# A change to a kernel

A Trainium2 kernel in Tile for eight cores. Each change is traced through the code before it is run; then its result is given, and at the end why.

## The inputs

From the reference program:

~~~python
D_MODEL = 1024
BATCH = 1
SEQ = 2048
DEPTH = 1
HEAD_DIM = 64
D_MIX = D_MODEL
D_ATTN = D_MIX // 2
D_SGU = D_MIX - D_ATTN
N_ATTN_HEADS = D_ATTN // HEAD_DIM
N_SGU_GROUPS = D_SGU // HEAD_DIM
SGU_GROUP_DIM = D_SGU // N_SGU_GROUPS
D_IN_PROJ = 3 * D_ATTN + 2 * D_SGU
DILATED_BRANCHES = ((128, 1), (512, 4), (2048, 16))
SGU_CHUNK = 128
D_FF = 4 * D_MODEL
N_REL_BUCKETS = 32
REL_MAX_DISTANCE = 1024
RMS_EPS = 1e-6
LN_EPS = 1e-5
NEG_INF = -1e30
kernel_name = "hymba_dilated_attn_gmlp_sandwich"
_drawn_inputs = setup_float32
def setup_float32(seed: int = 0) -> dict:
    key = jax.random.key(0)
    ks = jax.random.split(key, 16)
    f32 = jnp.float32
    def nrm(k, shape, scale):
        return jax.random.normal(k, shape, f32) * scale
    def gain(k, shape):
        return 1.0 + 0.05 * jax.random.normal(k, shape, f32)
    return {
        "x": jax.random.normal(ks[0], (BATCH, SEQ, D_MODEL), f32),
        "g_pre_mix": gain(ks[1], (DEPTH, D_MODEL)),
        "w_in": nrm(ks[2], (DEPTH, D_MODEL, D_IN_PROJ), D_MODEL ** -0.5),
        "sgu_ln_g": gain(ks[3], (DEPTH, D_SGU)),
        "sgu_ln_b": nrm(ks[4], (DEPTH, D_SGU), 0.02),
        "sgu_w": nrm(ks[5], (DEPTH, N_SGU_GROUPS, SGU_CHUNK, SGU_CHUNK), SGU_CHUNK ** -0.5),
        "sgu_b": gain(ks[6], (DEPTH, N_SGU_GROUPS, SGU_CHUNK)),
        "w_out": nrm(ks[7], (DEPTH, D_MIX, D_MODEL), D_MIX ** -0.5),
        "g_post_mix": gain(ks[8], (DEPTH, D_MODEL)),
        "g_pre_ffn": gain(ks[9], (DEPTH, D_MODEL)),
        "w_ff1": nrm(ks[10], (DEPTH, D_MODEL, D_FF), D_MODEL ** -0.5),
        "w_ff2": nrm(ks[11], (DEPTH, D_FF, D_MODEL), D_FF ** -0.5),
        "g_post_ffn": gain(ks[12], (DEPTH, D_MODEL)),
        "rel_bias": nrm(ks[13], (N_REL_BUCKETS, N_ATTN_HEADS), 0.5),
    }
def setup_float32(seed=0):
    import zlib
    import numpy as np
    out = dict(_drawn_inputs(seed))
    spreads = {}
    factors = {'sgu_ln_b': 5.746}
    for name, (base, spread) in spreads.items():
        noise = np.random.default_rng([zlib.crc32(name.encode()), seed]).standard_normal(out[name].shape)
        drawn = base * np.exp(spread * noise) if base else spread * noise
        out[name] = __import__('jax').numpy.asarray(drawn.astype(out[name].dtype))
    for name, factor in factors.items():
        out[name] = (out[name] * factor).astype(out[name].dtype)
    return out
def setup_inputs():
    return {k: jnp.asarray(v).astype(jnp.bfloat16) for k, v in setup_float32(0).items()}
~~~

## The kernel

This version passes the check below.

~~~python
import math
import ml_dtypes
import numpy as np
import concourse.bass as bass
from concourse import mybir
from concourse.libnrt import PhysicalAddress, get_fabric
from concourse.replica_groups import logical_to_physical_core_id
BF = mybir.dt.bfloat16
F32 = mybir.dt.float32
I32 = mybir.dt.int32
AF = mybir.ActivationFunctionType
OP = mybir.AluOpType
AX = mybir.AxisListType
ET = mybir.EngineType
SYNC = mybir.DependencyInfo(mybir.DependencyClass.Sync, mybir.DependencyReason.DATA)
NOSYNC = mybir.DependencyInfo(mybir.DependencyClass.NoSync, mybir.DependencyReason.DATA)
G = [list(range(8))]
NEG = -1e30
DILS = (1, 4, 16)
VB = 384
def input_shard_spec():
    seq = ("core_a", "core_b", "hbm")
    return {"x": (None, seq, None), "rel_bias": (None, seq)}
def _bucket(rel):
    n = np.abs(rel)
    nf = np.maximum(n, 1).astype(np.float32)
    large = 8 + (np.log(nf / np.float32(8)) / np.float32(math.log(128.0)) * np.float32(8)).astype(np.int32)
    large = np.minimum(large, 15)
    return np.where(rel > 0, 16, 0) + np.where(n < 8, n, large)
def _onehot():
    oh = np.zeros((32, 2, 3, 129), np.float32)
    for b, d in enumerate(DILS):
        for s in range(2):
            oh[_bucket(np.arange(-64, 65) * (d if s else -d)), s, b, np.arange(129)] = 1.0
    return oh.reshape(32, 774).astype(ml_dtypes.bfloat16)
def kernel(tc, ins, outs):
    nc = tc.nc
    with tc.manual_schedule(engines={ET.PE, ET.SP, ET.DVE, ET.Activation, ET.Pool}):
        _body(tc, nc, ins, outs)
def _body(tc, nc, ins, outs):
    x = ins["x"][0]
    w_in = ins["w_in"][0].rearrange("(k p) c -> p k c", p=128)
    w_out = ins["w_out"][0].rearrange("(k p) c -> p k c", p=128)
    w1 = ins["w_ff1"][0].rearrange("(k p) c -> p k c", p=128)
    w2 = ins["w_ff2"][0].rearrange("(k p) c -> p k c", p=128)
    out = outs[0][0].rearrange("(r i p) c -> p i r c", p=128, i=2)
    onehot_d = nc.inline_tensor(_onehot(), name="onehot_c")
    fvec = nc.dram_tensor("fvec", [3, VB], BF)
    mscr = nc.dram_tensor("mscr", [3, 2048], F32)
    with tc.sbuf_pool(name="pers", bufs=1) as P, tc.sbuf_pool(name="wts", bufs=14) as W, \
            tc.psum_pool(name="ps", bufs=4) as PS:
        att = tc.sbuf_pool(name="att", bufs=1)
        A = att.__enter__()
        xt = P.tile([128, 2, 1024], BF, name="xt")
        graw = [P.tile([8, 128], BF, name=f"graw{z}") for z in range(2)]
        xv = x.rearrange("(i p) c -> p i c", p=128)
        nc.sync.dma_start(out=xt[:, 0, :], in_=xv[:, 0, :])
        nc.scalar.dma_start(out=graw[0][:], in_=ins["g_pre_mix"][0].rearrange("(k p) -> k p", p=128))
        ident = P.tile([128, 128], BF, name="ident")
        nc.gpsimd.memset(ident[:], 0.0)
        nc.gpsimd.affine_select(out=ident[:], in_=ident[:], compare_op=OP.not_equal, fill=1.0, base=0,
                                pattern=[[-1, 128]], channel_multiplier=1)
        nc.sync.dma_start(out=xt[:, 1, :], in_=xv[:, 1, :])
        def wtile(src, name, shape=(128, 8, 512), after=None):
            t = W.tile(list(shape), BF, name=name, tag="w")
            d = nc.sync.dma_start(out=t[:], in_=src)
            if after is not None:
                tc.add_manual_dep(d.ins, after.ins.name, SYNC, reason="pace")
            return t
        wq = W.tile([128, 8, 512], BF, name="wq", tag="w")
        for z in range(4):
            nc.sync.dma_start(out=wq[:, 2 * z:2 * z + 2, :], in_=w_in[:, 2 * z:2 * z + 2, 0:512])
        wk = W.tile([128, 8, 512], BF, name="wk", tag="w")
        for z in range(2):
            for y in range(2):
                nc.sync.dma_start(out=wk[:, 4 * y:4 * y + 4, 256 * z:256 * z + 256],
                                  in_=w_in[:, 4 * y:4 * y + 4, 512 + 256 * z:768 + 256 * z])
            if z == 0:
                nc.sync.dma_start(out=graw[1][:], in_=ins["g_pre_ffn"][0].rearrange("(k p) -> k p", p=128))
                onehot = A.tile([32, 774], BF, name="onehot", tag="vg", bufs=2)
                nc.sync.dma_start(out=onehot[:], in_=onehot_d[:, :])
                rb = P.tile([32, 1], BF, name="rb")
                nc.sync.dma_start(out=rb[:], in_=ins["rel_bias"][:, :])
                rbrow = P.tile([1, 32], BF, name="rbrow")
                nc.sync.dma_start(out=rbrow[:], in_=ins["rel_bias"][:, :].rearrange("n o -> o n"))
        wv = W.tile([128, 8, 512], BF, name="wv", tag="w")
        for z in range(2):
            nc.sync.dma_start(out=wv[:, :, 256 * z:256 * z + 256], in_=w_in[:, :, 1024 + 256 * z:1280 + 256 * z])
        mhalf = P.tile([128, 1], F32, name="mhalf")
        nc.vector.memset(mhalf[:], -0.5)
        eps = P.tile([128, 1], F32, name="eps")
        nc.vector.memset(eps[:], 1e-6)
        warm = P.tile([128, 1], F32, name="warm")
        nc.scalar.activation(warm[:], mhalf[:], AF.Gelu_apprx_tanh)
        fvs = []
        for z in range(2):
            fv = A.tile([1, 3, VB], BF, name="fv", tag="fv", bufs=2)
            nc.gpsimd.memset(fv[:], NEG)
            fvs.append(fv)
        wz = A.tile([128, 512], BF, name="wz", tag="pT", bufs=6)
        nc.vector.memset(wz[:], 0.0)
        wp = PS.tile([128, 512], F32, name="warm_ps", tag="o")
        for _ in range(5):
            nc.tensor.matmul(wp[:], wz[:, 0:128], wz[:], start=True, stop=True)
        ones = P.tile([128, 128], F32, name="ones")
        nc.gpsimd.memset(ones[:], 1.0)
        flip = P.tile([128, 128], BF, name="flip")
        nc.gpsimd.memset(flip[:], 0.0)
        nc.gpsimd.affine_select(out=flip[:], in_=flip[:], compare_op=OP.not_equal, fill=1.0, base=-127,
                                pattern=[[1, 128]], channel_multiplier=1)
        half = P.tile([128, 2], BF, name="half")
        nc.gpsimd.memset(half[:], 0.0)
        nc.gpsimd.memset(half[0:64, 0:1], 1.0)
        nc.gpsimd.memset(half[64:128, 1:2], 1.0)
        def bank(tag, name, dt=F32):
            return PS.tile([128, 512 if dt == F32 else 1024], dt, name=name, tag=tag)
        def st(name, n=1):
            return P.tile([128, n], F32, name=name, tag="small", bufs=32)
        def rstd_of(ssq, d, eps, name, scale=None):
            m = st(name + "m")
            nc.vector.tensor_scalar(m[:], ssq, 1.0 / d if scale is None else scale, eps, OP.mult, OP.add)
            r = st(name + "r")
            nc.gpsimd.tensor_tensor(r[:], m[:], mhalf[:], OP.pow)
            return r
        gT = P.tile([128, 16], F32, name="gT")
        def sumsq(src, nm, dve=False):
            sq = P.tile([128, 1024], BF, name=nm + "sq", tag="junk", bufs=2)
            ss = P.tile([128, 1], F32, name=nm + "ss")
            if dve:
                nc.vector.scalar_tensor_tensor(sq[:], src, 1.0, src, OP.mult, OP.mult, accum_out=ss[:])
            else:
                nc.scalar.activation(sq[:], src, AF.Square, accum_out=ss[:])
            return ss
        def transposed(hn, dstT, goff, nm, i, first=1, tag="b", halves=(0, 1)):
            for hf in halves:
                pt = bank(tag, nm + f"pt{hf}", BF)
                for z in range(4):
                    k = 4 * hf + z
                    nc.tensor.transpose(pt[:, z * 128:(z + 1) * 128], hn[:, k * 128:(k + 1) * 128], ident[:])
                for z in range(4):
                    k = 4 * hf + z
                    o = dstT[:, k, i * 128:(i + 1) * 128]
                    if hf == first:
                        nc.scalar.activation(o, pt[:, z * 128:(z + 1) * 128], AF.Copy, scale=gT[:, goff + k:goff + k + 1])
                    else:
                        nc.vector.tensor_scalar(o, pt[:, z * 128:(z + 1) * 128], gT[:, goff + k:goff + k + 1], None, OP.mult)
        sguT = P.tile([128, 4, 256], BF, name="sguT")
        attnT = P.tile([128, 4, 256], BF, name="attnT")
        band = P.tile([128, 3, 256], BF, name="band")
        b1 = P.tile([128, 16, 16], BF, name="b1")
        b4 = P.tile([128, 4, 64], BF, name="b4")
        b16 = P.tile([128, 128], BF, name="b16")
        if True:
            hT = A.tile([128, 8, 256], BF, name="hT")
            qk = A.tile([128, 2, 2048], BF, name="qk")
            nc.gpsimd.memset(qk[64:128, :, :], 0.0)
            def gains(z):
                t = bank("b", f"gT_ps{z}", BF)
                nc.tensor.transpose(t[:, 0:8], graw[z][:], ident[0:8, 0:8])
                nc.vector.tensor_copy(gT[:, 8 * z:8 * z + 8], t[:, 0:8])
            gains(0)
            ks = [(0, 2, 4, 6, 7), (1, 3, 5)]
            banks = ((0, 2), (1, 3, 5), (4, 6, 7))
            pts = []
            def slot(i, k):
                for e, b in enumerate(banks):
                    if k in b:
                        return pts[i][e][:, b.index(k) * 128:b.index(k) * 128 + 128]
            for i in range(2):
                pts.append([bank("oob"[e], f"n{i}pt{e}", BF) for e in range(3)])
                for k in sum(banks, ()):
                    nc.tensor.transpose(slot(i, k), xt[:, i, k * 128:(k + 1) * 128], ident[:])
                for e in range(2):
                    for k in ks[e]:
                        o, src = hT[:, k, i * 128:(i + 1) * 128], slot(i, k)
                        if e:
                            nc.scalar.activation(o, src, AF.Copy, scale=gT[:, k:k + 1])
                        else:
                            nc.vector.tensor_scalar(o, src, gT[:, k:k + 1], None, OP.mult)
            xx = [sumsq(xt[:, 0, :], "n0"), sumsq(xt[:, 1, :], "n1", dve=True)]
            rs = []
            for i in range(2):
                m = st(f"n{i}m")
                nc.vector.tensor_scalar(m[:], xx[i][:], 1.0 / 1024, 1e-6, OP.mult, OP.add)
                r = P.tile([128, 1], F32, name=f"n{i}r")
                nc.gpsimd.tensor_tensor(r[:], m[:], mhalf[:], OP.pow)
                rs.append(r)
            diag = A.tile([128, 256], F32, name="diag", tag="rc", bufs=2)
            rrow = A.tile([128, 256], F32, name="rrow")
            for i in range(2):
                nc.vector.tensor_scalar(diag[:, 128 * i:128 * i + 128], ident[:], rs[i][:], None, OP.mult)
            def row_factors():
                t = bank("o", "rrow_ps")
                nc.tensor.matmul(t[:, 0:256], ones[:], diag[:], start=True, stop=True)
                nc.scalar.activation(rrow[:], t[:, 0:256], AF.Copy)
            sqk = A.tile([64, 8, 2, 256], BF, name="sqk", tag="s8")
            sv = A.tile([64, 8, 256], BF, name="sv", tag="s4")
            vT = A.tile([64, 2048], BF, name="vT", tag="r4")
            vaug = A.tile([128, 3, 16, 128], BF, name="vaug")
            nc.gpsimd.memset(vaug[:, :, :, 64:128], 1.0)
            def proj_q():
                ts = [bank("b", f"pjq{h}") for h in range(2)]
                for k in range(8):
                    for m in range(4):
                        nc.tensor.matmul(ts[m // 2][:, m % 2 * 256:m % 2 * 256 + 256], wq[:, k, m * 128:(m + 1) * 128], hT[:, k, :],
                                         start=(k == 0 and m % 2 == 0), stop=(k == 7), skip_group_check=True)
                bias_vectors()
                row_factors()
                gains(1)
                for h in range(2):
                    evict(0, (2 * h, 2 * h + 1), ts[h])
            def proj(w, which):
                for ms in ((0, 1), (2, 3)) if which != 1 else ((0, 1), (2,), (3,)):
                    t = bank("b", f"pj{which}{ms[0]}")
                    for k0 in (0, 4):
                        for u, m in enumerate(ms):
                            for k in range(k0, k0 + 4):
                                nc.tensor.matmul(t[:, u * 256:(u + 1) * 256], w[:, k, m * 128:(m + 1) * 128], hT[:, k, :],
                                                 start=(k == 0 and u == 0), stop=(k == 7), skip_group_check=True)
                    evict(which, ms, t)
            def evict(which, ms, t):
                n = len(ms)
                for par in range(2):
                    hs = slice(2 * ms[0] + par, 2 * ms[-1] + par + 1, 2)
                    o = sqk[:, hs, which, :] if which < 2 else sv[:, hs, :]
                    ps_ = slice(64 * par, 64 * par + 64)
                    nc.vector.scalar_tensor_tensor(o, t[ps_, 0:256 * n].rearrange("p (u n) -> p u n", u=n), 0.125 if which == 0 else 1.0,
                                                   rrow[ps_, :].unsqueeze(1).broadcast_to([64, n, 256]), OP.mult, OP.mult)
            def bias_vectors():
                for z in range(2):
                    t = bank("o", f"fv_ps{z}")
                    nc.tensor.matmul(t[0:1, 0:387], rb[:], onehot[:, 387 * z:387 * z + 387], start=True, stop=True)
                    nc.vector.tensor_copy(fvs[z][:, :, 127:256], t[0:1, 0:387].rearrange("p (b n) -> p b n", b=3))
                for b in range(3):
                    a = fvs[0][0:1, b, 0:256]
                    rows = [list(z) for z in a.ap]
                    nc.gpsimd.dma_start(out=band[:, b, :], in_=bass.AP(a.tensor, a.offset, [rows[0], [1, 128], [1, 256]]))
                nc.gpsimd.dma_start(out=fvec[:, :].unsqueeze(0), in_=fvs[1][:])
            proj_q()
            proj(wk, 1)
            qkr = qk[0:64].rearrange("p i (r f) -> p i r f", r=8)
            with tc.collective(replica_groups=G, shared_outs=[qkr, vT[:]], sems=2) as cc:
                inc = cc.remote_dma_broadcast_einops(qkr, sqk[:], remote_sem=cc.sems[0],
                                                     rearrange="R p S i f -> S p i R f")
                wzv = W.tile([128, 8, 512], BF, name="wzv", tag="w")
                for z in range(2):
                    nc.sync.dma_start(out=wzv[:, 4 * z:4 * z + 4, :], in_=w_in[:, 4 * z:4 * z + 4, 2048:2560])
                wzu = W.tile([128, 8, 512], BF, name="wzu", tag="w")
                nc.sync.dma_start(out=wzu[:, :, 0:256], in_=w_in[:, :, 1536:1792])
                proj(wv, 2)
                cc.wait_inc(cc.sems[0], inc, acquire=[qkr])
                inc2 = cc.remote_dma_broadcast_einops(vT[:].rearrange("p (r f) -> p r f", r=8), sv[:],
                                                      remote_sem=cc.sems[1], rearrange="R p S f -> S p R f")
                trig = cc.last_trigger
                cc.wait_inc(cc.sems[1], inc2, acquire=[vT[:]])
            wsraw = A.tile([128, 8, 128], BF, name="wsraw")
            d = nc.sync.dma_start(out=wsraw[:], in_=ins["sgu_w"][0].rearrange("g t s -> t g s"))
            tc.add_manual_dep(d.ins, trig.ins.name, SYNC, reason="pace")
            lng = A.tile([128, 512], BF, name="lng")
            nc.sync.dma_start(out=lng[:], in_=ins["sgu_ln_g"][0].partition_broadcast(128))
            lnb = A.tile([128, 512], BF, name="lnb")
            nc.sync.dma_start(out=lnb[:], in_=ins["sgu_ln_b"][0].partition_broadcast(128))
            bst = A.tile([128, 4, 128], BF, name="bst")
            sb4 = ins["sgu_b"][0].rearrange("(p h) t -> h p t", h=2)
            for h in range(2):
                nc.sync.dma_start(out=bst[64 * h:64 * h + 64, :, :], in_=sb4[h].partition_broadcast(64))
            gpm = P.tile([128, 1024], BF, name="gpm")
            gpf = P.tile([128, 1024], BF, name="gpf")
            nc.sync.dma_start(out=wzu[:, :, 256:512], in_=w_in[:, :, 1792:2048])
            wo = [None, None]
            wo[1] = wtile(w_out[:, 4:8, :], "wo1", (128, 4, 1024))
            wo[0] = wtile(w_out[:, 0:4, :], "wo0", (128, 4, 1024))
            nc.sync.dma_start(out=gpm[:], in_=ins["g_post_mix"][0].partition_broadcast(128))
            w1t = [wtile(w1[:, :, 512 * j:512 * j + 512], f"w1_{j}") for j in range(2)]
            q, kk = qk[:, 0, :], qk[:, 1, :]
            sq = A.tile([128, 2048], BF, name="sqn", tag="s8")
            nc.scalar.activation(sq[0:64, 0:1024], q[0:64, 0:1024], AF.Square)
            nc.vector.tensor_tensor(sq[64:128, :], kk[0:64, :], kk[0:64, :], OP.mult)
            nc.vector.tensor_tensor(sq[0:64, 1024:2048], q[0:64, 1024:2048], q[0:64, 1024:2048], OP.mult)
            vn = []
            def ln_stats(i):
                bs = st(f"bs{i}", 6)
                nc.vector.bn_stats(bs[:], vgs[i][:])
                mv = st(f"mv{i}", 2)
                nc.vector.bn_aggr(mv[:], bs[:])
                lns.append((mv, rstd_of(mv[:, 1:2], 1, 1e-5, f"ln{i}")))
            def ln_apply(i):
                mv, r = lns[i]
                v = A.tile([128, 512], BF, name=f"vn{i}")
                nc.gpsimd.tensor_scalar(v[:], vgs[i][:], mv[:, 0:1], r[:], OP.subtract, OP.mult)
                nc.gpsimd.tensor_tensor(v[:], v[:], lng[:], OP.mult)
                nc.gpsimd.tensor_tensor(v[:], v[:], lnb[:], OP.add)
                vn.append(v)
            lns = []
            q16 = q.rearrange("p (a r) -> p r a", r=16)
            k16 = kk.rearrange("p (a r) -> p r a", r=16)
            k4 = kk.rearrange("p (l r) -> p r l", r=4)
            qr = q.rearrange("p (a c r) -> p r c a", c=4, r=4)
            v16 = vT[:].rearrange("p (a r) -> p r a", r=16)
            v4 = vT[:].rearrange("p (l r) -> p r l", r=4)
            v1 = vT[:].rearrange("p (j i) -> p j i", j=16)
            def vtrans(b, act=False):
                t = bank("o" if act else "b", f"vt{b}", BF)
                for j in range(16):
                    src = v1[:, j, :] if b == 0 else v16[:, j, :] if b == 2 else v4[:, j // 4, 128 * (j % 4):128 * (j % 4) + 128]
                    nc.tensor.transpose(t[:, 64 * j:64 * j + 64], src, ident[0:64, 0:64])
                o, src = vaug[:, b, :, 0:64], t[:].rearrange("p (j d) -> p j d", d=64)
                if act:
                    nc.scalar.activation(o, src, AF.Copy)
                else:
                    nc.vector.tensor_copy(o, src)
            uT = A.tile([128, 4, 256], BF, name="uT")
            vgs = []
            def zv(i):
                t = bank("b", f"zv{i}")
                for k in range(8):
                    nc.tensor.matmul(t[:], hT[:, k, i * 128:(i + 1) * 128], wzv[:, k, :], start=(k == 0), stop=(k == 7))
                vg = A.tile([128, 512], F32, name="vg", tag="vg", bufs=2)
                nc.scalar.activation(vg[:], t[:], AF.Gelu_apprx_tanh, scale=rs[i][:])
                vgs.append(vg)
            zv(0)
            t = bank("o", "bn14")
            nc.tensor.matmul(t[:], flip[:], band[:, 0:2, :], start=True, stop=True)
            t2 = bank("o", "bn16")
            nc.tensor.matmul(t2[:, 0:128], flip[:], band[:, 2, 64:192], start=True, stop=True)
            nc.scalar.activation(b1[:].rearrange("p (r c) a -> p r c a", r=4),
                                 t[:, 0:256].rearrange("p (a c r) -> p r c a", c=4, r=4), AF.Copy)
            nc.scalar.activation(b4[:], t[:, 256:512].rearrange("p (a c) -> p c a", c=4), AF.Copy)
            nc.vector.tensor_copy(b16[:], t2[:, 0:128])
            mx = P.tile([128, 2], BF, name="mxn")
            def norms():
                t = bank("b", "nrm")
                for j in range(16):
                    nc.tensor.matmul(t[:, 2 * j:2 * j + 2], sq[:, 128 * j:128 * j + 128], half[:], start=True, stop=True)
                nc.vector.tensor_reduce(mx[:], t[:, 0:32].rearrange("p (j w) -> p w j", w=2), AX.X, OP.max)
            def zu(pr, between=None):
                t = bank("b", f"zu{pr}")
                for u in range(2):
                    m = 2 * pr + u
                    for k in range(8):
                        nc.tensor.matmul(t[:, u * 256:(u + 1) * 256], wzu[:, k, m * 128:(m + 1) * 128], hT[:, k, :],
                                         start=(k == 0), stop=(k == 7))
                if between:
                    between()
                z = A.tile([128, 2, 256], F32, name="zur", tag="rc", bufs=2)
                nc.vector.tensor_tensor(z[:], t[:].rearrange("p (u n) -> p u n", u=2),
                                        rrow[:].unsqueeze(1).broadcast_to([128, 2, 256]), OP.mult)
                nc.scalar.activation(uT[:, 2 * pr:2 * pr + 2, :], z[:], AF.Gelu_apprx_tanh)
            zu(0, norms)
            ln_stats(0)
            vtrans(0)
            flag = P.tile([1, 1], I32, name="flag")
            m2 = P.tile([1, 4], F32, name="m2")
            nc.vector.tensor_reduce(m2[:, 2:3], rbrow[:], AX.X, OP.max, apply_absolute_value=True)
            t = bank("b", "nrmT", BF)
            for w in range(2):
                nc.tensor.transpose(t[0:1, 128 * w:128 * w + 128], mx[:, w:w + 1], ident[:])
            nc.vector.tensor_reduce(m2[:, 0:2], t[0:1, 0:256].rearrange("p (w n) -> p w n", w=2), AX.X, OP.max)
            nc.vector.tensor_scalar(m2[:, 3:4], m2[:, 0:1], m2[:, 1:2], 900.0, OP.mult, OP.is_gt)
            nc.vector.scalar_tensor_tensor(flag[:], m2[:, 2:3], 8.0, m2[:, 3:4], OP.is_gt, OP.max)
            zv(1)
            nc.scalar.preload_act_table_set("natural_log_exp_and_others")
            ln_apply(0)
            vtrans(1)
            vtrans(2, act=True)
            fl = nc.values_load(flag[0:1, 0:1], engines=[ET.PE, ET.DVE, ET.Pool])
            with tc.If(fl > 0):
                bn = A.tile([128, 3, 256], BF, name="bn", tag="rc", bufs=2)
                nc.gpsimd.dma_start(out=bn[:], in_=bass.AP(fvec, 0, [[1, 128], [VB, 3], [1, 256]]))
                mst = A.tile([128, 3, 16], F32, name="mst", tag="rc", bufs=2)
                q1 = q.rearrange("p (j i) -> p j i", j=16)
                q4 = q.rearrange("p (l r) -> p r l", r=4)
                def maxes(qs, ks, bias, width, o, nm):
                    t = bank("b", nm)
                    n = len(qs)
                    tv = t[:].rearrange("p (u w) -> p u w", u=n)[:, :, 0:width]
                    for u in range(n):
                        nc.tensor.matmul(tv[:, u, :], qs[u], ks[u], start=(u == 0), stop=False, skip_group_check=True)
                    for u, bt in enumerate(bias):
                        nc.tensor.matmul(tv if len(bias) == 1 else tv[:, u, :], flip[:], bt, start=False, stop=True,
                                         skip_group_check=True)
                    nc.vector.tensor_reduce(o, tv, AX.X, OP.max)
                def pairs(qv, kv, nt, b, j0):
                    L = 128 * nt
                    for j in range(1, nt - 1, 2):
                        maxes([qv(j), qv(j + 1)], [kv[:, 128 * z - 64:128 * z + 192] for z in (j, j + 1)],
                              [bn[:, b, :].unsqueeze(1).broadcast_to([128, 2, 256])], 256, mst[:, b, j0 + j:j0 + j + 2],
                              f"mp{b}_{j0}_{j}")
                    maxes([qv(0), qv(nt - 1)], [kv[:, 0:192], kv[:, L - 192:L]], [bn[:, b, 64:256], bn[:, b, 0:192]], 192,
                          mst[:, b, j0:j0 + nt:nt - 1], f"me{b}_{j0}")
                pairs(lambda j: q1[:, j, :], kk, 16, 0, 0)
                for r4 in range(4):
                    pairs(lambda j: q4[:, r4, 128 * j:128 * j + 128], k4[:, r4, :], 4, 1, 4 * r4)
                    rs = range(4 * r4, 4 * r4 + 4)
                    maxes([q16[:, r, :] for r in rs], [k16[:, r, :] for r in rs],
                          [bn[:, 2, 64:192].unsqueeze(1).broadcast_to([128, 4, 128])], 128, mst[:, 2, 4 * r4:4 * r4 + 4], f"m16_{r4}")
                wr = [mscr[0].rearrange("(j i) -> i j", j=16), mscr[1].rearrange("(j i r) -> i r j", r=4, j=4),
                      mscr[2].rearrange("(i j) -> i j", j=16)]
                for b in range(3):
                    src = mst[:, b, :] if b != 1 else mst[:, 1, :].rearrange("p (r j) -> p r j", r=4)
                    nc.gpsimd.dma_start(out=wr[b], in_=src)
                m3 = A.tile([128, 3, 128], F32, name="m3", tag="rc", bufs=2)
                for b in range(3):
                    nc.gpsimd.dma_start(out=m3[64:80, b, :], in_=mscr[b].rearrange("(a r) -> r a", r=16))
                mj = A.tile([128, 128], BF, name="mj", tag="rc", bufs=2)
                rr = slice(64, 80)
                nc.vector.tensor_tensor(m3[rr, 0], m3[rr, 0], m3[rr, 1], OP.max)
                nc.vector.tensor_tensor(mj[rr], m3[rr, 0], m3[rr, 2], OP.max)
                nc.vector.tensor_tensor(q[rr].rearrange("p (a r) -> p a r", r=16),
                                        mj[rr].unsqueeze(2).broadcast_to([16, 128, 16]),
                                        ident[rr, 64:80].unsqueeze(1).broadcast_to([16, 128, 16]), OP.mult)
                nc.vector.memset(kk[rr], -1.0)
            so = A.tile([64, 8, 256], BF, name="so", tag="s4")
            so_t = so[:].rearrange("p s (a c r) -> p r c s a", c=4, r=4)
            o_ps = [bank("o", f"o{r}") for r in range(4)]
            ov = [o[:].rearrange("p (c a) -> p c a", c=4) for o in o_ps]
            def scores(parts, n, name, dve=False):
                t = bank("b", name)
                for z, (ks, qs, c0, shp, bt) in enumerate(parts):
                    o = t[:, c0:c0 + int(np.prod(shp))]
                    if len(shp) == 2:
                        o = o.rearrange("p (c a) -> p c a", c=shp[0])
                    elif len(shp) == 3:
                        o = o.rearrange("p (r c a) -> p r c a", r=shp[0], c=shp[1])
                    nc.tensor.matmul(o, ks, qs, start=(z == 0), stop=dve, skip_group_check=True)
                for z, (ks, qs, c0, shp, bt) in enumerate(parts):
                    if bt is None:
                        continue
                    m = int(np.prod(bt.shape[1:]))
                    if not dve:
                        nc.tensor.matmul(t[:, c0:c0 + m], ident[:], bt, start=False, stop=True, skip_group_check=True)
                    else:
                        tv = t[:, c0:c0 + m].rearrange("p (u a) -> p u a", u=bt.shape[1])
                        nc.vector.tensor_tensor(tv, tv, bt, OP.add)
                p = A.tile([128, 512], BF, name="p_" + name, tag="pT", bufs=6)
                nc.scalar.activation(p[:, 0:n], t[:, 0:n], AF.Exp)
                return p
            def task1(jp):
                parts, pv, c0 = [], [], 0
                for j in (2 * jp, 2 * jp + 1):
                    lo, hi = max(0, 8 * j - 4), min(128, 8 * j + 12)
                    wl, m = lo - (8 * j - 4), hi - lo
                    parts.append((kk[:, 128 * j:128 * j + 128], qr[:, :, :, lo:hi], c0, (4, 4, m), b1[:, :, wl:wl + m]))
                    pv.append((j, lo, hi, c0, 16 * m))
                    c0 += 16 * m
                if 0 < jp < 7:
                    both = b1[:].rearrange("p c a -> p (c a)").unsqueeze(1).broadcast_to([128, 2, 256])
                    parts = [parts[0][:4] + (both,), parts[1][:4] + (None,)]
                p = scores(parts, c0, f"s1_{jp}", dve=jp in (1, 3, 5))
                def emit():
                    for j, lo, hi, s0, n in pv:
                        for r4 in range(4):
                            nc.tensor.matmul(ov[r4][:, :, lo:hi], vaug[:, 0, j, :],
                                             p[:, s0 + n // 4 * r4:s0 + n // 4 * (r4 + 1)].rearrange("p (c a) -> p c a", c=4),
                                             start=(j == 0), stop=False, skip_group_check=True)
                return emit
            def task16(r4):
                parts = [(k16[:, 4 * c + r4, :], q16[:, 4 * c + r4, :], 128 * c, (128,),
                          b16[:].unsqueeze(1).broadcast_to([128, 4, 128]) if c == 0 else None) for c in range(4)]
                p = scores(parts, 512, f"s16_{r4}", dve=True)
                def emit():
                    for c in range(4):
                        nc.tensor.matmul(o_ps[r4][:, 128 * c:128 * c + 128], vaug[:, 2, 4 * c + r4, :],
                                         p[:, 128 * c:128 * c + 128], start=False, stop=False, skip_group_check=True)
                return emit
            def task4(r4, jp):
                parts, pv, c0 = [], [], 0
                for j in (2 * jp, 2 * jp + 1):
                    lo, hi = max(0, 32 * j - 16), min(128, 32 * j + 48)
                    wl, m = lo - (32 * j - 16), hi - lo
                    parts.append((k4[:, r4, 128 * j:128 * j + 128], qr[:, r4, :, lo:hi], c0, (4, m), b4[:, :, wl:wl + m]))
                    pv.append((j, lo, hi, c0, 4 * m))
                    c0 += 4 * m
                p = scores(parts, c0, f"s4_{r4}{jp}", dve=(r4 == 0))
                def emit():
                    for j, lo, hi, s0, n in pv:
                        nc.tensor.matmul(ov[r4][:, :, lo:hi], vaug[:, 1, 4 * r4 + j, :],
                                         p[:, s0:s0 + n].rearrange("p (c a) -> p c a", c=4),
                                         start=False, stop=(j == 3), skip_group_check=True)
                    if jp == 1:
                        rc = A.tile([64, 512], F32, name=f"rc{r4}", tag="rc", bufs=2)
                        cols = [(0, 2), (2, 4)] if r4 == 3 else [(0, 4)]
                        for a, b in cols:
                            nc.scalar.activation(rc[:, 128 * a:128 * b], o_ps[r4][64:128, 128 * a:128 * b], AF.Ln)
                        for a, b in cols:
                            nc.scalar.activation(rc[:, 128 * a:128 * b], rc[:, 128 * a:128 * b], AF.Exp, scale=-1.0)
                        for a, b in cols:
                            nc.vector.tensor_tensor(so_t[:, r4, a:b], o_ps[r4][0:64, 128 * a:128 * b].rearrange("p (c s a) -> p c s a", c=b - a, s=8),
                                                    rc[:, 128 * a:128 * b].rearrange("p (c s a) -> p c s a", c=b - a, s=8), OP.mult)
                return emit
            tasks = [(task1, (jp,)) for jp in range(8)]
            for r4 in range(4):
                tasks += [(task16, (r4,)), (task4, (r4, 0)), (task4, (r4, 1))]
            tasks.insert(4, tasks.pop(8))
            mxs = A.tile([128, 4, 256], BF, name="mxs")
            def ws_transpose():
                wsT = A.tile([128, 8, 128], BF, name="wsT")
                t = bank("b", "wsT_ps", BF)
                for g in range(8):
                    nc.tensor.transpose(t[:, g * 128:(g + 1) * 128], wsraw[:, g, :], ident[:])
                nc.vector.tensor_copy(wsT[:].rearrange("p g t -> p (g t)"), t[:])
                return wsT
            def mixing(i, tag):
                ts = slice(i * 128, (i + 1) * 128)
                for pr in range(2):
                    t = bank(tag, f"mx{i}{pr}")
                    for u in range(2):
                        p = 2 * pr + u
                        nc.tensor.matmul(t[:, u * 256:(u + 1) * 256], vn[i][:, p * 128:(p + 1) * 128],
                                         wsT[:, 2 * p:2 * p + 2, :], start=True, stop=True)
                    tv = t[:].rearrange("p (u h n) -> p h u n", u=2, h=2)
                    for h in range(2):
                        hs = slice(64 * h, 64 * h + 64)
                        nc.vector.tensor_tensor(mxs[hs, 2 * pr:2 * pr + 2, ts], tv[hs, h], bst[hs, 2 * pr:2 * pr + 2, :], OP.add)
                nc.vector.tensor_tensor(sguT[:, 0:2, ts], mxs[:, 0:2, ts], uT[:, 0:2, ts], OP.mult)
            pend = []
            for n, (f, a) in enumerate(tasks):
                if n == 9:
                    ln_stats(1)
                    ln_apply(1)
                if n == 14:
                    wsT = ws_transpose()
                if n == 16:
                    mixing(0, "b")
                if n == 18:
                    mixing(1, "b")
                pend.append(f(*a))
                if n >= 3:
                    pend.pop(0)()
            for e in pend:
                e()
            ra = A.tile([64, 8, 256], BF, name="ra", tag="r4")
            with tc.collective(replica_groups=G, shared_outs=[ra[:]], sems=1) as cc:
                inc = cc.remote_dma_broadcast_einops(ra[:], so[:], remote_sem=cc.sems[0], rearrange="R p S f -> S p R f")
                trig = cc.last_trigger
                cc.wait_inc(cc.sems[0], inc, acquire=[ra[:]])
            w1t += [wtile(w1[:, :, 512 * j:512 * j + 512], f"w1_{j}", after=trig if j == 2 else None) for j in range(2, 8)]
            nc.sync.dma_start(out=gpf[:], in_=ins["g_post_ffn"][0].partition_broadcast(128))
            zu(1)
            nc.vector.tensor_tensor(sguT[:, 2:4], mxs[:, 2:4], uT[:, 2:4], OP.mult)
            nc.vector.tensor_copy(attnT[0:64], ra[:, 0:8:2, :])
            nc.vector.tensor_copy(attnT[64:128], ra[:, 1:8:2, :])
        att.__exit__(None, None, None)
        w2t = [wtile(w2[:, 4 * j:4 * j + 4, :], f"w2_{j}", (128, 4, 1024)) for j in range(8)]
        with tc.sbuf_pool(name="ffn", bufs=1, reuse_waits="tile") as F:
            x1 = F.tile([128, 2, 1024], BF, name="x1")
            h2T = F.tile([128, 8, 256], BF, name="h2T")
            def times(bank_, g, h, nm):
                y = F.tile([128, 512], BF, name=nm + "y", tag="y", bufs=4)
                nc.vector.tensor_tensor(y[:], bank_[:], g[:, 512 * h:512 * h + 512], OP.mult)
                return y
            def squares(banks, g, nm, scale=None):
                ss = st(nm + "ss", 2)
                ys = []
                for h in range(2):
                    sq = P.tile([128, 1024], BF, name=nm + "sq", tag="junk", bufs=2)
                    nc.scalar.activation(sq[:, 0:512], banks[h][:], AF.Square, accum_out=ss[:, h:h + 1])
                    if h == 0:
                        ys.append(times(banks[h], g, h, nm))
                s1 = st(nm + "s1")
                nc.vector.tensor_tensor(s1[:], ss[:, 0:1], ss[:, 1:2], OP.add)
                r = rstd_ln(s1[:], nm, 1.0 / 1024 if scale is None else scale)
                ys.append(times(banks[1], g, 1, nm))
                return r, ys
            def residual(r, ys, res, dst, nm):
                for h in range(2):
                    cs = slice(512 * h, 512 * h + 512)
                    nc.vector.scalar_tensor_tensor(dst[:, cs], ys[h][:], r[:], res[:, cs], OP.mult, OP.add)
            nc.scalar.preload_act_table_set("natural_log_exp_and_others")
            def rstd_ln(ssq, nm, scale):
                lr = st(nm + "l")
                nc.scalar.activation(lr[:], ssq, AF.Ln, scale=scale, bias=eps[:])
                r = st(nm + "r")
                nc.scalar.activation(r[:], lr[:], AF.Exp, scale=-0.5)
                return r
            mb = [[bank("b", f"mo{i}{h}") for h in range(2)] for i in range(2)]
            fhs = [F.tile([128, 32, 128], BF, name="fh", tag="fh", bufs=2) for _ in range(2)]
            def ff1(i, cs):
                for c4 in cs:
                    t = bank("b", f"f1_{i}{c4}")
                    for k0, k1 in ((0, 4), (4, 8)) if i + c4 == 0 else ((0, 8),):
                        for u in range(4):
                            for k in range(k0, k1):
                                nc.tensor.matmul(t[:, u * 128:(u + 1) * 128], w1t[c4][:, k, u * 128:(u + 1) * 128],
                                                 h2T[:, k, i * 128:(i + 1) * 128], start=(k == 0 and u == 0), stop=(k == 7),
                                                 skip_group_check=True)
                    rl = F.tile([128, 512], F32, name="rl", tag="rl", bufs=2)
                    nc.vector.tensor_scalar(rl[:], t[:], 0.0, None, OP.max)
                    nc.scalar.activation(fhs[i][:, 4 * c4:4 * c4 + 4, :].rearrange("p u n -> p (u n)"), rl[:], AF.Square)
            def post_mix(i):
                r, ys = squares(mb[i], gpm, f"pm{i}")
                residual(r, ys, xt[:, i, :], x1[:, i, :], f"pm{i}")
            def row_factor(i):
                sq = P.tile([128, 1024], BF, name=f"xq{i}", tag="junk", bufs=2)
                ss = st(f"xs{i}")
                nc.scalar.activation(sq[:], x1[:, i, :], AF.Square, accum_out=ss[:])
                m = st(f"xm{i}")
                nc.vector.tensor_scalar(m[:], ss[:], 1.0 / 1024, 1e-6, OP.mult, OP.add)
                rf = P.tile([128, 2], F32, name=f"rf{i}")
                nc.vector.reciprocal(rf[:, 0:1], m[:])
                nc.vector.scalar_tensor_tensor(rf[:, 1:2], rf[:, 0:1], 1.0 / 1024, rf[:, 0:1], OP.mult, OP.mult)
                return rf
            def mix_parts(steps):
                for i, ks, hs in steps:
                    for h in hs:
                        for k in ks:
                            src = sguT if k >= 4 else attnT
                            nc.tensor.matmul(mb[i][h][:], src[:, k % 4, i * 128:(i + 1) * 128],
                                             wo[k // 4][:, k % 4, 512 * h:512 * h + 512], start=(k == 4), stop=(k == 3))
            mix_parts([(0, (4, 5), (0, 1)), (1, (4, 5), (0, 1)), (0, (6, 7), (0, 1)), (0, (0, 1, 2, 3), (0, 1))])
            post_mix(0)
            mix_parts([(1, (6, 7), (0, 1)), (1, (0, 1, 2, 3), (0,)), (1, (0,), (1,))])
            transposed(x1[:, 0, :], h2T, 8, "m0", 0, 0, "o", (0,))
            mix_parts([(1, (1, 2), (1,))])
            transposed(x1[:, 0, :], h2T, 8, "m0", 0, 0, "o", (1,))
            mix_parts([(1, (3,), (1,))])
            post_mix(1)
            ff1(0, (0, 1))
            transposed(x1[:, 1, :], h2T, 8, "m1", 1, 0, "o")
            ff1(0, (2,))
            rfs = [row_factor(i) for i in range(2)]
            parts = [(0, 64, 2), (64, 32, 4), (96, 32, 4)]
            res, gpr, rfr, pair = [], [], [], {}
            for p, (t0, n, g) in enumerate(parts):
                w = 1024 // g
                xr = F.tile([128, w], BF, name=f"xr{p}")
                fr = F.tile([128, 2], F32, name=f"fr{p}")
                gp = F.tile([128, w], BF, name=f"gp{p}") if p < 2 else gpr[1]
                for z in range(g):
                    zs = slice(n * z, n * z + n)
                    nc.gpsimd.dma_start(out=xr[zs, :], in_=x1[t0:t0 + n, 1, w * z:w * z + w])
                    nc.gpsimd.dma_start(out=fr[zs, :], in_=rfs[1][t0:t0 + n, :])
                    if p < 2:
                        nc.gpsimd.dma_start(out=gp[zs, :], in_=ins["g_post_ffn"][0][w * z:w * z + w].partition_broadcast(n))
                res.append(xr)
                gpr.append(gp)
                rfr.append(fr)
            pair[2] = F.tile([128, 128], F32, name="pair2")
            nc.gpsimd.tensor_tensor(pair[2][:, 0:64], ident[:, 0:64], ident[:, 64:128], OP.add)
            nc.gpsimd.tensor_copy(pair[2][:, 64:128], pair[2][:, 0:64])
            pair[4] = F.tile([128, 128], F32, name="pair4")
            nc.gpsimd.tensor_tensor(pair[4][:, 0:32], pair[2][:, 0:32], pair[2][:, 32:64], OP.add)
            for z in range(1, 4):
                nc.gpsimd.tensor_copy(pair[4][:, 32 * z:32 * z + 32], pair[4][:, 0:32])
            ff1(0, range(3, 8))
            gps = F.tile([128, 1024], F32, name="gps")
            nc.vector.tensor_scalar(gps[:], gpf[:], rfs[0][:, 0:1], None, OP.mult)
            ff1(1, range(8))
            gprs = []
            for p, (t0, n, g) in enumerate(parts):
                gs = F.tile([128, 1024 // g], F32, name=f"gs{p}")
                nc.vector.tensor_scalar(gs[:], gpr[p][:], rfr[p][:, 0:1], None, OP.mult)
                gprs.append(gs)
            fab = get_fabric()
            gas = [W.tile([128, 8, 512], BF, name=f"ga{j}", tag="w") for j in range(4)]
            pieces = [[(gas[0][:], 0, 512), (gas[1][:], 512, 1024)], [(gas[2][:], 0, 512)],
                      [(gas[3][:, :, 0:256], 0, 256)], [(gas[3][:, :, 256:512], 0, 256)]]
            with tc.collective(replica_groups=G, shared_outs=[g[:] for g in gas], sems=5) as cc:
                def to_rank0(j, y2, base):
                    for arm in tc.SwitchCoreId([ET.Pool], n=128):
                        me = arm.logical % 8
                        pa = PhysicalAddress.from_phys(logical_to_physical_core_id(arm.logical - me, arm.node_id_4), node_id=arm.node_id_4)
                        m = fab.get_dma_mask(arm.pa.rid, int(arm.pa.se_id), pa.rid, int(pa.se_id))
                        for p, (dst, a, b) in enumerate(pieces[j]):
                            cc.remote_dma(dst[:, me, :], y2[:, a:b], remote_sem=cc.sems[base + p], pid=pa.pnc,
                                          routing_id=pa.rid, dma_engine_mask=m)
                    for p, (dst, a, b) in enumerate(pieces[j]):
                        for arm in tc.SwitchCoreId([ET.Pool, ET.SP], n=128):
                            if arm.logical % 8 == 0:
                                cc.wait_inc(cc.sems[base + p], 16 * 4 + 8 * 4, acquire=[dst])
                                if j == 0:
                                    nc.sync.dma_start(out=out[:, 0, :, a:b], in_=dst)
                                    continue
                                t0, n, g = parts[j - 1]
                                ob = outs[0][0].rearrange("(r i b t) (z c) -> i b z t r c", r=8, i=2, t=n, z=g)
                                for z in range(g):
                                    nc.sync.dma_start(out=ob[1, t0 // n, z], in_=dst[n * z:n * z + n])
                fb = [bank("o", f"f2_0{h}") for h in range(2)]
                for h in range(2):
                    for f in range(32):
                        nc.tensor.matmul(fb[h][:], fhs[0][:, f, :], w2t[f // 4][:, f % 4, 512 * h:512 * h + 512],
                                         start=(f == 0), stop=(f == 31))
                y2 = F.tile([128, 1024], BF, name="y2", tag="y2", bufs=1)
                rf, yf = squares(fb, gps, "pf0", rfs[0][:, 1:2])
                residual(rf, yf, x1[:, 0, :], y2[:], "pf0")
                to_rank0(0, y2, 0)
                def finish(p, fb, ss):
                    g = parts[p][2]
                    w = 1024 // g
                    sp = bank("b", f"sp{p}")
                    nc.tensor.matmul(sp[:, 0:1], pair[g][:], ss[:], start=True, stop=True)
                    y = F.tile([128, 512], BF, name=f"yb{p}", tag="y", bufs=4)
                    nc.vector.tensor_tensor(y[:, 0:w], fb[:, 0:w], gprs[p][:], OP.mult)
                    r = rstd_ln(sp[:, 0:1], f"pb{p}", rfr[p][:, 1:2])
                    y3 = F.tile([128, 512], BF, name=f"y3{p}", tag="y3", bufs=2)
                    nc.vector.scalar_tensor_tensor(y3[:, 0:w], y[:, 0:w], r[:], res[p][:], OP.mult, OP.add)
                    to_rank0(1 + p, y3, 2 + p)
                late = None
                for p, (t0, n, g) in enumerate(parts):
                    w = 1024 // g
                    fb = bank("o", f"f2_1{p}")
                    for f in range(32):
                        if f == 8 and late is not None:
                            finish(*late)
                        for z in range(g):
                            nc.tensor.matmul(fb[n * z:n * z + n, 0:w], fhs[1][:, f, t0:t0 + n],
                                             w2t[f // 4][:, f % 4, w * z:w * z + w],
                                             start=(f == 0), stop=(f == 31), skip_group_check=True)
                    ss = st(f"pb{p}")
                    sq = P.tile([128, 1024], BF, name=f"pbq{p}", tag="junk", bufs=2)
                    nc.scalar.activation(sq[:, 0:w], fb[:, 0:w], AF.Square, accum_out=ss[:])
                    late = (p, fb, ss)
                finish(*late)
~~~

## The check

Each version is built for the chip and then run in the instruction-level simulator with its race detector on. The run must end, and the outputs must be finite and agree with the reference within bounds. A version can fail by a data race, a semaphore race, a deadlock, NaN or inf, wrong values, a read of memory that it has not written, or a refusal by the build. The simulator fills memory that was never written with NaN and refuses most reads of bytes that still belong to an earlier tile. Tile gives a tile its slot at its first write; tiles of one tag take their slots in the order in which the code first writes them, while other ready work may be reordered; a deadlock over slots is found when the kernel is built.

## Change 1, to the kernel above

~~~diff
--- before.py
+++ after.py
@@ -484,9 +484,11 @@
                             nc.scalar.activation(rc[:, 128 * a:128 * b], o_ps[r4][64:128, 128 * a:128 * b], AF.Ln)
                         for a, b in cols:
                             nc.scalar.activation(rc[:, 128 * a:128 * b], rc[:, 128 * a:128 * b], AF.Exp, scale=-1.0)
-                        for a, b in cols:
-                            nc.vector.tensor_tensor(so_t[:, r4, a:b], o_ps[r4][0:64, 128 * a:128 * b].rearrange("p (c s a) -> p c s a", c=b - a, s=8),
+                        def scale():
+                            for a, b in cols:
+                                nc.vector.tensor_tensor(so_t[:, r4, a:b], o_ps[r4][0:64, 128 * a:128 * b].rearrange("p (c s a) -> p c s a", c=b - a, s=8),
                                                     rc[:, 128 * a:128 * b].rearrange("p (c s a) -> p c s a", c=b - a, s=8), OP.mult)
+                        return scale
                 return emit
             tasks = [(task1, (jp,)) for jp in range(8)]
             for r4 in range(4):
@@ -513,22 +515,29 @@
                         hs = slice(64 * h, 64 * h + 64)
                         nc.vector.tensor_tensor(mxs[hs, 2 * pr:2 * pr + 2, ts], tv[hs, h], bst[hs, 2 * pr:2 * pr + 2, :], OP.add)
                 nc.vector.tensor_tensor(sguT[:, 0:2, ts], mxs[:, 0:2, ts], uT[:, 0:2, ts], OP.mult)
-            pend = []
+            pend, late = [], None
             for n, (f, a) in enumerate(tasks):
                 if n == 9:
                     ln_stats(1)
                     ln_apply(1)
-                if n == 14:
+                if n == 10:
                     wsT = ws_transpose()
-                if n == 16:
+                if n == 12:
                     mixing(0, "b")
-                if n == 18:
+                if n == 17:
                     mixing(1, "b")
                 pend.append(f(*a))
+                if late:
+                    late()
+                    late = None
                 if n >= 3:
-                    pend.pop(0)()
+                    late = pend.pop(0)()
+            if late:
+                late()
             for e in pend:
-                e()
+                late = e()
+                if late:
+                    late()
             ra = A.tile([64, 8, 256], BF, name="ra", tag="r4")
             with tc.collective(replica_groups=G, shared_outs=[ra[:]], sems=1) as cc:
                 inc = cc.remote_dma_broadcast_einops(ra[:], so[:], remote_sem=cc.sems[0], rearrange="R p S f -> S p R f")
~~~

### Trace

1. The hunks.
 - Hunk 1, `task4.emit`: the DVE multiply into `so_t[:, r4, a:b]` moves into a nested `scale()`, which `emit` returns when `jp == 1`. It touches `o_ps[r4]` (PSUM tag "o"), `rc` (tag "rc", 2 slots) and `so` (tag "s4").
 - Hunk 2, the task loop: a variable `late` runs the returned closure one trip later, after the next `f(*a)`. `ws_transpose` moves from n=14 to n=10, `mixing(0)` from 16 to 12, and `mixing(1)` from 18 to 17. These touch tag "b" (4 banks), `wsT`, `mxs` and `sguT`.
 - Hunk 3, the tail: `late` is flushed after the loop, then each remaining `e()` is followed by its own closure.

2. Names in the closure. Is anything bound too late? `scale` reads `rc`, `cols`, `r4`, `o_ps` and `so_t`. `rc` and `cols` are locals of that one call of `emit`, and `r4` is the argument of that call of `task4`. `a` and `b` are assigned by the `for` inside `scale`, so they are local there. The broken continuation line sits inside parentheses. `return scale` stands at the depth of the `if jp == 1:` body, so `jp == 0` returns None, as do the emits of `task1` and `task16`. Bindings are sound.

3. Is every closure called exactly once? The list holds 8 + 12 = 20 tasks. After `tasks.insert(4, tasks.pop(8))`, index 4 is `task16(0)` and 5 to 8 are `task1(4..7)`. Indices 9 and 10 are `task4(0,0)` and `task4(0,1)`, 11 is `task16(1)`, 12 and 13 are `task4(1,*)`, 14 is `task16(2)`, 15 and 16 are `task4(2,*)`, 17 is `task16(3)`, and 18 and 19 are `task4(3,*)`.
 - Trips n=0..2: no pop, `late` stays None.
 - n=3 pops task 0, result None.
 - n=13 pops task 10: `late` = scale for r4=0; at n=14 it runs after task 14's scores, and then the pop of task 11 sets None.
 - n=16 pops task 13: scale for r4=1 runs at n=17.
 - n=19 pops task 16: scale for r4=2 is flushed by `if late: late()` after the loop.
 - The tail emits 17, 18 and 19; the last returns scale for r4=3, called at once.
 All four run, each before the collective that reads `so[:]`.

4. Can an `rc` slot be overwritten before its delayed read, or wait for ever? First writes by Act are rc0 at n=13, rc1 at n=16, rc2 at n=19 and rc3 in the tail. rc2 needs the slot of rc0, whose last reader is the DVE scale at n=14. rc3 needs the slot of rc1, whose reader is scale at n=17. Both readers are traced before the writer that needs their release. The next "rc" tile, `zur` of `zu(1)`, comes after all scales. Two slots suffice without a cycle.

5. Could DVE's new order form a cycle at n=14? DVE order is task 14's bias add, then scale 0. The add waits for PE's scores of task 14, which follow emit 10 on PE. Scale 0 waits for Act's Ln and Exp on rc0, traced at n=13 before Act's Exp of `p_s16_2`. That Exp waits for the add, which is ahead of scale on DVE. Nothing waits on a later entry of its own queue. At n=17 DVE has `mixing(1)`, task 17's add, then scale 1; the same argument holds with rc1's Act work at n=16.

6. Does delaying the read of `o_ps[r4]` let PE overwrite it? The last writers of `ov[0]` are emit 10's matmuls, with `stop=(j == 3)`. The `task1` emits write all four `ov`, but the last is task 8, popped at n=11. Emits 11 to 19 address only `o_ps[1..3]`. The next tag "o" tiles are the transposes after the attention block, after every scale in code order, so the slot release includes the scales. The Trainium skill says that two engines in one bank collide only within the same 32-partition quadrant; Act reads rows 64 to 127 and DVE rows 0 to 63, with the Act result also a dependency of DVE. The move exposes no write.

7. `ws_transpose` at n=10. Who writes `wsraw` before it? The SP DMA `out=wsraw[:]` is traced before the loop, held behind the V broadcast's trigger, which does not depend on the task loop. The `wsT_ps` bank takes the tag "b" slot after scores 9; the tile four back is scores 6, read by its Exp on Act. That Exp waits only for earlier scores. The DVE copy to `wsT` follows task 9's add (r4=0, so `dve=True`) and precedes task 10's add. PE's transposes precede task 10's scores, so the copy can complete. Closed.

8. `mixing(0, "b")` at n=12. Its inputs: `vn[0]` comes from `ln_apply(0)`, traced before the loop, with `lng` and `lnb` DMAs ahead of it; `wsT` from n=10; `bst` from DMAs before the loop; `uT[:, 0:2]` from `zu(0)`. `mxs` is made before the loop. It takes two "b" banks, in order after scores 11. The slots four back are scores 8 and scores 9 (`wsT_ps`, scores 10 and scores 11 lie between), each ended by an Exp already issued. Each `mx` bank is drained by DVE adds in the same call, so the scores that later reuse those banks have a reader ahead of them.

9. `mixing(1, "b")` at n=17. Does `vn[1]` exist and is it written? `ln_apply(1)` appends it at n=9, after `ln_stats(1)`, and Pool writes it in three operations. Those need `vgs[1]` from `zv(1)`, and DVE's `m` for the power, all earlier. PE may stall on slower Pool work, but Pool has nothing pending on the later task loop. `sguT[:, 0:2, ts]` covers columns 128 to 255, disjoint from the first half. The later `zu(1)` multiply reads `mxs[:, 2:4]` for both halves, written by then.

10. The p tiles (tag "pT", 6 slots). `pend` holds at most 4 before the pop, as the append and pop order is unchanged; the closures hold no p tile. The `so` slot in "s4" follows `sv`, read by the second broadcast that is already issued; so's first write is still DVE's r4=0 scale. No space total changes, as no tile is added. The "small" tiles keep their order.

11. Operand legality. The moved multiply has the same operands: one PSUM input from partition 0, `rc` from partition 0 and `so` from partition 0. The Trainium skill allows a VectorE instruction at most one tensor input from PSUM, which holds here. The order of PE accumulation into `o_ps` is untouched, so the has_written state and the sums stay as before.

12. Weighing. No step leaves a fault. The riskiest new access is the delayed read of `rc` and `o_ps[r4]`, one trip late; it closes on `late()` standing before `late = pend.pop(0)()` and on the flush before the tail, which put every reader ahead of the tile that reuses its slot. The earlier `mixing` calls have all their sources traced before them. The forecast is a pass.

Verdict before the run: it passes the check (chance of passing: 93 in 100).

### Result

The version passed the check.

## Why change 1 passed

A near version read memory that it had not written, or went out of bounds:

~~~text
concourse.bass_interp.WorkerFailure: Worker process crashed during simulation: 7 (exit code 1)
Worker 7 raised RuntimeError: Attempt to read data for sbuf tensor so_691 (id: 77) accessed memory that's potentially conflicting with
- sv_238 (line 197, id: 45)
~~~

From that version to this one:

~~~diff
--- before.py
+++ after.py
@@ -533,4 +533,6 @@
                 if n >= 3:
                     late = pend.pop(0)()
+            if late:
+                late()
             for e in pend:
                 late = e()
~~~

The change holds because each of the four `scale()` closures runs once before the broadcast that sends `so[:]`. It could most easily have broken at the end of the loop. On trip n=19, `late = pend.pop(0)()` pops task 16, `task4(2, 1)`, and stores the scale for r4=2. No later trip calls it, and the tail loop begins with `late = e()`, which overwrites the name. The two lines between the loops, `if late:` and `late()`, run it first.

The near version lacks exactly those two lines. There the columns `so_t[:, 2, ...]` get no write, while r4=0 (called at n=14), r4=1 (n=17) and r4=3 (tail) do. `so` and `sv` share `tag="s4"`, and the pool has one buffer, so the unwritten bytes still belong to `sv`. The message names `so_691` as the tensor read and `sv_238` as the conflicting tile. The reader is likely the broadcast with `so[:]` as its source, which the message does not name.

The rule comes from the check's text and the message: most reads of bytes that still belong to an earlier tile are refused, this one among them. The moved `ws_transpose` and `mixing` calls have their sources traced before them, and the `rc` readers precede each reuse of a slot.

On a chip. No chip run of this version is shown, and a pass in the simulator leaves that open.

The trace in hindsight. The forecast was right. Step 3 decided it: the scale for r4=2 "is flushed by `if late: late()` after the loop", which is the very call the near version lacks; step 10 names `sv` as the earlier owner of the slot. Step 8 is false in "The slots four back are scores 8 and scores 9" and "each ended by an Exp already issued". The "b" order is scores 9, `wsT_ps`, scores 10, scores 11, then the two `mx` banks, so these reuse scores 9 and `wsT_ps`; the latter is released by the DVE `nc.vector.tensor_copy` into `wsT`, issued at n=10. The conclusion stands. Step 7 is incomplete in "That Exp waits only for earlier scores": task 6 is `task1(5)`, which has `dve=True`, so its Exp also waits for the DVE add traced at n=6, which is earlier, and the step still closes. Step 1 counts three hunks where the diff prints two; the tail is in the second. The pass settles the slot and order doubts of steps 4, 5, 7, 8 and 9 for the build and simulator only.

To carry over. When work is deferred by one loop trip through a variable, check what the last trip leaves in it and that the code after the loop runs it before reusing the name. Where the skipped work alone writes part of a tile that shares a slot, a reader of that part can meet the earlier tile's bytes.
